# A change to a kernel

A Trainium2 kernel in Tile. Each change is traced through the code before it is run; then its result is given, and at the end why.

## The inputs

From the reference program:

~~~python
D_MODEL = 1024
BATCH = 1
SEQ = 512
DEPTH = 1
N_MEM = 256
D_FF = 2816
D_CONV = D_MODEL
CONV_WIDTH = 31
D_SGU = D_MODEL
SGU_GROUPS = 4
CHUNK = 128
X_HEADS = 4
X_HEAD_DIM = D_MODEL // X_HEADS
D_IN = 2 * D_CONV + 2 * D_SGU + 2 * D_MODEL
EPS_RMS = 1e-6
EPS_LN = 1e-5
kernel_name = "hybrid_conformer_gmlp_memxattn_block"
_drawn_inputs = setup_inputs
def setup_inputs(seed: int = 0) -> dict:
    key = jax.random.key(seed)
    ks = jax.random.split(key, 32)
    def dense(k, shape, fan_in):
        return jax.random.normal(k, shape, jnp.float32) * (fan_in ** -0.5)
    def gain(k, shape):
        return 1.0 + 0.02 * jax.random.normal(k, shape, jnp.float32)
    def small(k, shape):
        return 0.02 * jax.random.normal(k, shape, jnp.float32)
    L = DEPTH
    return {
        "x": jax.random.normal(ks[0], (BATCH, SEQ, D_MODEL), jnp.float32),
        "mem": jax.random.normal(ks[1], (BATCH, N_MEM, D_MODEL), jnp.float32),
        "ffn1_norm": gain(ks[2], (L, D_MODEL)),
        "ffn1_w_gu": dense(ks[3], (L, D_MODEL, 2 * D_FF), D_MODEL),
        "ffn1_w_down": dense(ks[4], (L, D_FF, D_MODEL), D_FF),
        "mix_norm": gain(ks[5], (L, D_MODEL)),
        "w_in": dense(ks[6], (L, D_MODEL, D_IN), D_MODEL),
        "b_in": small(ks[7], (L, D_IN)),
        "conv_w": dense(ks[8], (L, CONV_WIDTH, D_CONV), CONV_WIDTH),
        "conv_b": small(ks[9], (L, D_CONV)),
        "conv_ln_g": gain(ks[10], (L, D_CONV)),
        "conv_ln_b": small(ks[11], (L, D_CONV)),
        "w_a_out": dense(ks[12], (L, D_CONV, D_MODEL), D_CONV),
        "sgu_ln_g": gain(ks[13], (L, D_SGU)),
        "sgu_ln_b": small(ks[14], (L, D_SGU)),
        "sgu_w": dense(ks[15], (L, SGU_GROUPS, CHUNK, CHUNK), CHUNK),
        "sgu_b": gain(ks[16], (L, SGU_GROUPS, CHUNK)),
        "w_b_out": dense(ks[17], (L, D_SGU, D_MODEL), D_SGU),
        "w_out": dense(ks[18], (L, D_MODEL, D_MODEL), D_MODEL),
        "xattn_norm": gain(ks[19], (L, D_MODEL)),
        "mem_norm": gain(ks[20], (L, D_MODEL)),
        "w_q": dense(ks[21], (L, D_MODEL, D_MODEL), D_MODEL),
        "w_kv": dense(ks[22], (L, D_MODEL, 2 * D_MODEL), D_MODEL),
        "w_o": dense(ks[23], (L, D_MODEL, D_MODEL), D_MODEL),
        "ffn2_norm": gain(ks[24], (L, D_MODEL)),
        "ffn2_w_gu": dense(ks[25], (L, D_MODEL, 2 * D_FF), D_MODEL),
        "ffn2_w_down": dense(ks[26], (L, D_FF, D_MODEL), D_FF),
        "final_norm": gain(ks[27], (D_MODEL,)),
    }
def setup_inputs(seed=0):
    import zlib
    import numpy as np
    out = dict(_drawn_inputs(seed))
    spreads = {}
    factors = {'ffn1_norm': 6.219,
     'mix_norm': 4.545,
     'b_in': 4.824,
     'conv_b': 16.87,
     'conv_ln_g': 49.438,
     'conv_ln_b': 47.773,
     'sgu_ln_g': 21.979,
     'sgu_ln_b': 22.479,
     'sgu_b': 8.0,
     'xattn_norm': 8.0,
     'mem_norm': 8.0,
     'ffn2_norm': 24.282,
     'final_norm': 30.436}
    for name, (base, spread) in spreads.items():
        noise = np.random.default_rng([zlib.crc32(name.encode()), seed]).standard_normal(out[name].shape)
        drawn = base * np.exp(spread * noise) if base else spread * noise
        out[name] = __import__('jax').numpy.asarray(drawn.astype(out[name].dtype))
    for name, factor in factors.items():
        out[name] = (out[name] * factor).astype(out[name].dtype)
    return out
~~~

## The kernel

This version passes the check below. Parts that the changes do not touch are left out, as marked.

~~~python
import math
from collections import deque
from contextlib import ExitStack
import concourse.bass as bass
import concourse.tile as tile
from concourse import mybir
from concourse.masks import make_identity
from concourse._compat import with_exitstack
F32 = mybir.dt.float32
F32R = mybir.dt.float32r
AF = mybir.ActivationFunctionType
ALU = mybir.AluOpType
PSUM = bass.MemoryType.PSUM
P = 128
D = 1024
T = 512
NM = 256
DT = D // P
TT = T // P
MT = NM // P
DFF = 2816
FT = DFF // P
CW = 31
GROUPS = 4
GD = D // GROUPS
HEADS = 4
HD = D // HEADS
EPS_RMS = 1e-6
EPS_LN = 1e-5
HT2 = T // 2
NPL = 6
NPAIR = FT - NPL
CHUNKS = ((0, 2), (2, 4), (4, 6), (6, 8), (8, 11))
MM_US, SPLIT_US, OP_US = 0.65, 1.14, 0.66
VECS = [("ffn1_norm", 8), ("mix_norm", 8), ("xattn_norm", 8), ("mem_norm", 8), ("ffn2_norm", 8),
# ... lines 36 to 41 left out
NV = _o
VW = 416
@with_exitstack
def conformer_layer(ctx: ExitStack, tc: tile.TileContext, xT, memT, vecs, rows, w_gp1, w_gs1, w_dn1, w_in_f, w_in_t,
                    w_a, w_b, sgu_wT, w_out, w_q, w_k, w_v, w_o, w_gp2, w_gs2, w_dn2, outT):
    nc = tc.nc
    V, S, G, PE = nc.vector, nc.scalar, nc.gpsimd, nc.tensor
    const = ctx.enter_context(tc.tile_pool(name="const", bufs=1))
    per = ctx.enter_context(tc.tile_pool(name="per", bufs=1))
    ps = ctx.enter_context(tc.tile_pool(name="ps", bufs=6, space=PSUM))
    ps2 = ctx.enter_context(tc.tile_pool(name="ps2", bufs=2, space=PSUM))
    vec = const.tile([P, VW], F32, name="vec")
    h = const.tile([P, DT, T], F32, name="h")
    ident = const.tile([P, P], F32, name="ident")
    ones = const.tile([P, P], F32, name="ones")
    avg = const.tile([P, P], F32, name="avg")
    mhalf = vec[:, NV:NV + TT]
    make_identity(nc, ident)
    G.memset(ones, 1.0)
    G.memset(avg, 1.0 / D)
    G.memset(mhalf, -0.5)
    per.tile([P, 24], F32, name="fill")
    pool = {}
    evs = [7]
    def stage(stack, sizes, n_ev):
        for name in sizes:
            pool[name] = stack.enter_context(tc.tile_pool(name=name, bufs=1, reuse_waits="tile"))
        evs[0] = n_ev
    def col(name, i):
        return vec[:, VOFF[name] + i:VOFF[name] + i + 1]
    def ev(name, n=T, dt=F32):
        return pool["tmp"].tile([P, n], dt, tag="ev", name=name, bufs=evs[0])
    def wfetch(srcs, name):
        raw = pool["wpool"].tile([P, 1024], F32, tag="raw", name=name, bufs=4)
        n = 0
        for src in srcs:
            m = src.shape[1] * src.shape[2]
            nc.sync.dma_start(out=raw[:, n:n + m], in_=src.rearrange("p k c -> p (k c)"))
            n += m
        return raw[:, :n]
    def wsplit(raw, c, name):
        n = raw.shape[1]
        hi = pool["wpool"].tile([P, 1024], F32R, tag="whi", name=name + "h", bufs=3)[:, :n]
        lo = pool["wpool"].tile([P, 1024], F32R, tag="wlo", name=name + "l", bufs=3)[:, :n]
        S.copy(out=hi, in_=raw)
        V.tensor_tensor(out=lo, in0=raw, in1=hi.bitcast(F32), op=ALU.subtract)
        return hi.rearrange("p (k c) -> p k c", c=c), lo.rearrange("p (k c) -> p k c", c=c)
    def wload(src, name):
        return wsplit(wfetch([src], name), src.shape[2], name)
    def mm3(out, whi, wlo, ahi, alo, start, stop):
        PE.matmul(out, whi, ahi, start=start, stop=False)
        PE.matmul(out, whi, alo, start=False, stop=False)
        PE.matmul(out, wlo, ahi, start=False, stop=stop)
    soon, later = deque(), deque()
    room = [None]
    def spend(us):
        if room[0] is not None:
            room[0] = min(room[0], 4.0) - us
            while (soon or later) and room[0] > 0:
                steps = soon or later
                used = next(steps[0], None)
                if used is None:
                    steps.popleft()
                    continue
                room[0] -= used
                if steps is later and len(steps) > 1:
                    steps[0], steps[1] = steps[1], steps[0]
    def finish(steps):
        while steps:
            for _ in steps.popleft():
                pass
    def new_ps(name):
        return ps.tile([P, T], F32, tag="mm", name=name)
    def part(acc, wsrc, ahi, alo, k0, k1, name):
        nk = wsrc.shape[1]
        whi, wlo = wload(wsrc[:, k0:k1, :], f"{name}w{k0}")
        for k in range(k0, k1):
            mm3(acc, whi[:, k - k0, :], wlo[:, k - k0, :], ahi[k], alo[k], k == 0, k == nk - 1)
        spend(SPLIT_US - MM_US * (k1 - k0) * acc.shape[1] / T)
    def linear(wsrc, ahi, alo, name, n=T):
        nk = wsrc.shape[1]
        acc = new_ps(name)[:, :n]
        for k0 in range(0, nk, 8):
            part(acc, wsrc, ahi, alo, k0, min(nk, k0 + 8), name)
        return acc
    def linear_pair(wsrcs, ahi, alo, name):
        accs = [new_ps(f"{name}{i}") for i in range(2)]
        for k0 in range(0, DT, DT // 2):
            ks = slice(k0, k0 + DT // 2)
            whi, wlo = wsplit(wfetch([w[:, ks, :] for w in wsrcs], f"{name}w{k0}"), P, f"{name}w{k0}")
            for k in range(k0, k0 + DT // 2):
                for i in range(2):
                    c = i * DT // 2 + k - k0
                    mm3(accs[i], whi[:, c, :], wlo[:, c, :], ahi[k], alo[k], k == 0, k == DT - 1)
        return accs
    def linear_rows(wsrc, ahi, alo, ntok, name):
        nk = wsrc.shape[1]
        accs = [new_ps(f"{name}{t}") for t in range(ntok)]
        for k0 in range(0, nk, 2):
            whi, wlo = wload(wsrc[:, k0:k0 + 2, :], f"{name}w{k0}")
            for k in (k0, k0 + 1):
                for t in range(ntok):
                    a_h, a_l = ahi[k][:, t * P:(t + 1) * P], alo[k][:, t * P:(t + 1) * P]
                    PE.matmul(accs[t], a_h, whi[:, k - k0, :], start=k == 0, stop=False)
                    PE.matmul(accs[t], a_h, wlo[:, k - k0, :], start=False, stop=False)
                    PE.matmul(accs[t], a_l, whi[:, k - k0, :], start=False, stop=k == nk - 1)
            spend(SPLIT_US - MM_US * 2 * ntok)
        return accs
    def split(hi, lo, src):
        S.copy(out=hi, in_=src)
        V.tensor_tensor(out=lo, in0=src, in1=hi.bitcast(F32), op=ALU.subtract)
    def split_scaled(hi, lo, src, g):
        S.activation(hi, src, AF.Copy, scale=g)
        V.scalar_tensor_tensor(out=lo, in0=src, scalar=g, in1=hi.bitcast(F32), op0=ALU.mult, op1=ALU.subtract)
    def add_square(acc, src, first):
        if first:
            S.activation(acc, src, AF.Square)
        else:
            sq = ev("sq", acc.shape[1])
            S.activation(sq, src, AF.Square)
            V.tensor_tensor(out=acc, in0=acc, in1=sq, op=ALU.add)
    def pow_mhalf(ms, n, name):
        r = per.tile([P, TT], F32, tag="rcol", name=name, bufs=3)[:, :n]
        G.tensor_tensor(out=r, in0=ms, in1=mhalf[:, :n], op=ALU.pow)
        return r
    def rstat(accs, n, eps, name, copy=True):
        nt = n // P
        pc = ps2.tile([P, T], F32, tag="st", name=name + "c")[:, :nt]
        for t in range(nt):
            for i, acc in enumerate(accs):
                PE.matmul(pc[:, t:t + 1], acc[:, t * P:(t + 1) * P], avg[:, 0:1], start=i == 0, stop=i == len(accs) - 1)
        ms = per.tile([P, TT], F32, tag="ms", name=name + "m", bufs=2)[:, :nt]
        V.tensor_scalar(out=ms, in0=pc, scalar1=eps, scalar2=None, op0=ALU.add)
        rc = pow_mhalf(ms, nt, name + "r")
        dg = ev(name + "d", n)
        for t in range(nt):
            V.tensor_scalar(out=dg[:, t * P:(t + 1) * P], in0=ident, scalar1=rc[:, t:t + 1], scalar2=None, op0=ALU.mult)
        pb = ps2.tile([P, T], F32, tag="st", name=name + "b")[:, :n]
        PE.matmul(pb, ones, dg, start=True, stop=True)
        if not copy:
            return rc, pb
        rb = per.tile([P, n], F32, tag=f"rb{n}", name=name + "rb", bufs=1)
        S.copy(out=rb, in_=pb)
        return rc, rb
    def new_acc(name):
        return per.tile([P, T], F32, tag="acc", name=name, bufs=1)
    def slot(name, dt=F32):
        return pool["big"].tile([P, T], dt, tag="s", name=name, bufs=50)
    def pair(name):
        return slot(name + "h", F32R), slot(name + "l", F32R)
    def add_half(m, pd, ts=slice(0, T)):
        V.scalar_tensor_tensor(out=h[:, m, ts], in0=pd, scalar=0.5, in1=h[:, m, ts], op0=ALU.mult, op1=ALU.add)
    FFN_POOLS = ("xops", "wp", "wt", "wr", "wtt", "fp", "tmp")
    def raw2(name):
        return pool["wr"].tile([P, 2048], F32, tag="r", name=name, bufs=2)
    def tt(name):
        return pool["wtt"].tile([P, 1024], F32R, tag="t", name=name, bufs=8)
    def pt6(name, dt=F32R):
        return pool["wp"].tile([P, 1536], dt, tag="p", name=name, bufs=4)
    def t8(name):
        return pool["wt"].tile([P, 2048], F32, tag="t", name=name, bufs=1)
    def f4(name):
        return pool["fp"].tile([P, 2, T], F32R, tag="f", name=name, bufs=6)
    def b128(t):
        return t.rearrange("p (k c) -> p k c", c=P)
    def plain_x():
        his = [f4(f"xh{i}") for i in range(4)]
        los = [pt6(f"xl{i}") for i in range(3)]
        return [his[k // 2][:, k % 2, :] for k in range(DT)], [los[k // 3][:, k % 3 * T:(k % 3 + 1) * T] for k in range(DT)]
    def plain_split(raw, name, src=None):
        hi, lo = tt(name + "h"), tt(name + "l")
        if src is None:
            split(hi, lo, raw)
        else:
            S.copy(out=hi, in_=raw)
            S.activation(lo, raw, AF.Copy, scale=-1.0)
            G.dma_start(out=lo, in_=src, accum_op=ALU.add)
        return b128(hi), b128(lo)
    def plain_mm(accs, w, xh, xl, kh, ks, gu=(0, 1)):
        whi, wlo = w
        for i in gu:
            for k in ks:
                kk = kh * 4 + k
                mm3(accs[i], whi[:, i * 4 + k, :], wlo[:, i * 4 + k, :], xh[kk], xl[kk], kk == 0, kk == DT - 1)
    def plain_up(w_gp, j, xh, xl, by_dma):
        raw = raw2(f"pw{j}")
        nc.sync.dma_start(out=raw, in_=w_gp[j])
        accs = [new_ps(f"pl{j}{i}") for i in range(2)]
        for kh in range(2):
            s = slice(kh * 1024, (kh + 1) * 1024)
            w = plain_split(raw[:, s], f"pw{j}{kh}", w_gp[j][:, s] if by_dma else None)
            plain_mm(accs, w, xh, xl, kh, range(4))
        return accs
    def plain_f(accs, rb, fd, i):
        pg, pu = accs
        g1 = ev("g1")
        u1 = ev("u1")
        if rb is not None:
            V.tensor_tensor(out=g1, in0=pg, in1=rb, op=ALU.mult)
            S.activation(g1, g1, AF.Silu)
            V.tensor_tensor(out=u1, in0=pu, in1=rb, op=ALU.mult)
            V.tensor_tensor(out=u1, in0=g1, in1=u1, op=ALU.mult)
        else:
            S.activation(g1, pg, AF.Silu)
            V.tensor_tensor(out=u1, in0=pu, in1=g1, op=ALU.mult)
        split(fd[0][:, i, :], fd[1][:, i, :], u1)
    OPS = ("a11", "a21", "a12", "a22", "m7", "m6", "m5", "m3")
    def normed(g, rb, tf, pf):
        x, src = [], []
        for i in range(4):
            if i < 2:
                la, lb = tf[:, i * 1024:i * 1024 + T], tf[:, i * 1024 + T:(i + 1) * 1024]
            elif i == 2:
                la, lb = pf[:, :T], pf[:, T:1024]
            else:
                la, lb = pf[:, 1024:], ev("lb")
            for t, k in ((la, 2 * i), (lb, 2 * i + 1)):
                V.scalar_tensor_tensor(out=t, in0=h[:, k, :], scalar=col(g, k), in1=rb, op0=ALU.mult, op1=ALU.mult)
            hi, lo = (pool["xops"].tile([P, 8 * HT2], F32R, tag="x", name=f"x{c}{i}", bufs=8) for c in "hl")
            if i < 3:
                lab = tf[:, i * 1024:(i + 1) * 1024] if i < 2 else pf[:, :1024]
                split(hi[:, :1024], lo[:, :1024], lab)
            else:
                split(hi[:, :T], lo[:, :T], la)
                split(hi[:, T:1024], lo[:, T:1024], lb)
            x.append((hi, lo))
            src.append((la, lb))
        return x, src
    def operands(x, src):
        out = []
        for (hi, lo), (la, lb) in zip(x, src):
            a11, a21, a12, a22 = la[:, :HT2], la[:, HT2:], lb[:, :HT2], lb[:, HT2:]
            ma, mb = ev("ma"), ev("mb")
            m7, m6, s1, r = ma[:, :HT2], ma[:, HT2:], mb[:, :HT2], mb[:, HT2:]
            V.tensor_tensor(out=m7, in0=a11, in1=a21, op=ALU.subtract)
            V.tensor_tensor(out=s1, in0=a21, in1=a22, op=ALU.subtract)
            V.tensor_tensor(out=m6, in0=s1, in1=a11, op=ALU.subtract)
            V.tensor_tensor(out=r, in0=a12, in1=m6, op=ALU.add)
            split(hi[:, 4 * HT2:6 * HT2], lo[:, 4 * HT2:6 * HT2], ma)
            nh, nl = hi[:, 6 * HT2:], lo[:, 6 * HT2:]
            S.activation(nh, mb, AF.Copy, scale=-1.0)
            V.scalar_tensor_tensor(out=nl, in0=mb, scalar=-1.0, in1=nh.bitcast(F32), op0=ALU.mult, op1=ALU.subtract)
            out.append({n: (hi[:, c * HT2:(c + 1) * HT2], lo[:, c * HT2:(c + 1) * HT2]) for c, n in enumerate(OPS)})
        return out
    def strassen_w(src, name):
        raw = raw2(name)
        nc.sync.dma_start(out=raw, in_=src)
        ph, pl = pt6(name + "ph"), pt6(name + "pl")
        n = 1536
        S.copy(out=ph, in_=raw[:, :n])
# ... lines 292 to 310 left out
        return out
    def prod(bank, w, x, nm, start):
        wn, xn = nm
        whi, wlo = w[wn]
        for i in range(4):
            ahi, alo = x[i][xn]
            PE.matmul(bank, whi[:, i, :], ahi, start=start and i == 0, stop=False, skip_group_check=True)
            PE.matmul(bank, whi[:, i, :], alo, start=False, stop=False, skip_group_check=True)
            PE.matmul(bank, wlo[:, i, :], ahi, start=False, stop=i == 3, skip_group_check=True)
    def strassen_double(srcs, x, name):
        bx, by, bv, bz = (new_ps(name + c) for c in "xyvz")
        a, b, v, z = (ev(name + "s" + c) for c in "abvz")
        for i, src in enumerate(srcs):
# ... lines 324 to 335 left out
        S.copy(out=z, in_=bz)
# ... lines 337 to 341 left out
    def double_f(srcs, x, fd, name):
        c11, c21, n12, n22 = strassen_double(srcs, x, name)
        for half, (u, g) in enumerate(((c11, n12), (c21, n22))):
            S.activation(g, g, AF.Silu, scale=-1.0)
            V.tensor_tensor(out=u, in0=u, in1=g, op=ALU.mult)
            s = slice(half * HT2, (half + 1) * HT2)
            u3 = u.rearrange("p (i t) -> p i t", i=2)
            split(fd[0][:, :, s], fd[1][:, :, s], u3)
    def new_f(d):
        return f4(f"fh{d}"), f4(f"fl{d}")
    def down_w(w_dn, q, c0, c1, name):
        nk = (c1 - c0) * 2
        per_block = 1024 // (nk * P)
        raw = raw2(name)[:, :2 * nk * P]
# ... lines 356 to 365 left out
    def down_mm(out, w, fds, ks, ts=slice(0, T)):
        nk = 2 * len(fds)
        for k in ks:
            fh, fl = fds[k // 2]
            mm3(out, w[0][:, k, :], w[1][:, k, :], fh[:, k % 2, ts], fl[:, k % 2, ts], k == 0, k == nk - 1)
    def down(w_dn, ci, fs, done, last=None):
        c0, c1 = CHUNKS[ci]
        fds = [fs[d] for d in range(c0, c1)]
        nk = 2 * (c1 - c0)
        for q in range(DT // 2):
            w = down_w(w_dn, q, c0, c1, f"dn{ci}{q}")
            if last is not None and q == DT // 2 - 1:
                pd = new_ps(f"d{ci}{2 * q}")
                down_mm(pd, w[0], fds, range(nk))
                add_half(2 * q, pd)
                done(2 * q)
                last(w[1], fds, nk)
                continue
            pds = [new_ps(f"d{ci}{2 * q + i}") for i in range(2)]
            for ks in (range(0, nk - 2), range(nk - 2, nk)):
                for i in range(2):
                    down_mm(pds[i], w[i], fds, ks)
            for i in range(2):
                add_half(2 * q + i, pds[i])
                done(2 * q + i)
    def ffn(firsts, g, acc, nm, w_gp, w_gs, w_dn, done, last=None):
        tf, pf = t8("xf"), pt6("xg", F32)
        _, rb = rstat([acc], T, EPS_RMS, nm)
        x, src = normed(g, rb, tf, pf)
        xh, xl = ([x[k // 2][c][:, k % 2 * T:(k % 2 + 1) * T] for k in range(DT)] for c in range(2))
        fs = {0: new_f(0)}
        for j in range(2):
            plain_f(firsts[j], rb, fs[0], j)
        for j in range(2, NPL):
            if j % 2 == 0:
                fs[j // 2] = new_f(j // 2)
            plain_f(plain_up(w_gp, j, xh, xl, True), None, fs[j // 2], j % 2)
            if j == 2:
                ops = operands(x, src)
        after = {2: 0, 4: 1, 6: 2, 8: 3}
        if NPL // 2 - 1 in after:
            down(w_dn, after[NPL // 2 - 1], fs, lambda m: None)
        for d in range(NPL // 2, FT // 2):
            fs[d] = new_f(d)
            j = 2 * d - NPL
            double_f([w_gs[j], w_gs[j + 1]], ops, fs[d], f"s{d}")
            if d in after:
                down(w_dn, after[d], fs, lambda m: None)
        down(w_dn, len(CHUNKS) - 1, fs, done, last)
    with ExitStack() as stack:
        stage(stack, FFN_POOLS, 7)
        HF = DT // 2
        xh, xl = plain_x()
        raws = [raw2(f"first{j}") for j in range(2)]
        for k in range(DT):
            nc.sync.dma_start(out=h[:, k, :], in_=xT[:, k, :])
            if k == 0:
                nc.sync.dma_start(out=vec[:, :NV], in_=vecs)
            if k % 2 == 0:
                j, kh = k // 2 % 2, k // HF
                s = slice(kh * 1024, (kh + 1) * 1024)
                nc.sync.dma_start(out=raws[j][:, s], in_=w_gp1[j][:, s])
        firsts = [[new_ps(f"f{j}{i}") for i in range(2)] for j in range(2)]
        ws = {}
        for k in range(DT):
            split_scaled(xh[k], xl[k], h[:, k, :], col("ffn1_norm", k))
            kh, kk = k // HF, k % HF
            if kk < 2:
                ws[kk] = plain_split(raws[kk][:, kh * 1024:(kh + 1) * 1024], f"fw{kk}{kh}")
            if kk == 0:
                continue
            for j in range(2):
                plain_mm(firsts[j], ws[j], xh, xl, kh, (0, 1) if kk == 1 else (kk,))
        acc = new_acc("acc0")
        for k in range(DT):
            add_square(acc, h[:, k, :], k == 0)
        accs = [acc]
        def done1(m):
            if m == 0:
                accs[0] = new_acc("acc1")
            add_square(accs[0], h[:, m, :], m == 0)
        ffn(firsts, "ffn1_norm", acc, "n1", w_gp1, w_gs1, w_dn1, done1)
        acc = accs[0]
    middle = ctx.enter_context(ExitStack())
    stage(middle, ("wpool", "xp", "big", "tmp"), 5)
    xhi = pool["xp"].tile([P, DT, T], F32R, name="xhi")
    xlo = pool["xp"].tile([P, DT, T], F32R, name="xlo")
    xh = [xhi[:, k, :] for k in range(DT)]
    xl = [xlo[:, k, :] for k in range(DT)]
    def split_x(m, g):
        split_scaled(xhi[:, m, :], xlo[:, m, :], h[:, m, :], col(g, m))
    def prep(m, g, acc):
        split_x(m, g)
        add_square(acc, h[:, m, :], m == 0)
    mh, ml = [], []
    macc = per.tile([P, NM], F32, tag="macc", name="macc", bufs=1)
    def mem_operands(k0):
        raw = wfetch([memT[:, k0:k0 + HF, :]], f"mem{k0}")
        for k in range(HF):
            if k % 2 == 0:
                hi, lo = pair(f"m{k0 + k}")
            c = slice(k % 2 * NM, (k % 2 + 1) * NM)
            m = raw[:, k * NM:(k + 1) * NM]
            split_scaled(hi[:, c], lo[:, c], m, col("mem_norm", k0 + k))
            add_square(macc, m, k0 + k == 0)
            mh.append(hi[:, c])
            ml.append(lo[:, c])
    for k0 in range(0, DT, HF):
        mem_operands(k0)
    mrc, mrb = rstat([macc], NM, EPS_RMS, "nm")
    kts = []
    def key(m):
        if m % 2 == 0:
            kts.append(slot(f"kt{m}"))
        pk = linear(w_k[m], mh, ml, f"pk{m}", n=NM)
        V.tensor_tensor(out=kts[-1][:, m % 2 * NM:(m % 2 + 1) * NM], in0=pk, in1=mrb, op=ALU.mult)
        spend(OP_US / 2)
    for m in range(6):
        key(m)
        if m == 1:
            _, rb = rstat([acc], T, EPS_RMS, "n2")
            for k in range(DT):
                t = ev("xn")
                V.scalar_tensor_tensor(out=t, in0=h[:, k, :], scalar=col("mix_norm", k), in1=rb, op0=ALU.mult,
                                       op1=ALU.mult)
                split(xh[k], xl[k], t)
    csum = slot("csum")
    aps, cv, done = [], {}, []
    def conv(i):
        c = slot(f"cv{i}")
        cv[i] = c
        for back in range(CW):
            o, w = c[:, back:], col("conv_w", i * CW + CW - 1 - back)
            if back == 0:
                S.activation(o, aps[i], AF.Identity, scale=w, bias=col("conv_b", i))
            else:
                V.scalar_tensor_tensor(out=o, in0=aps[i][:, :T - back], scalar=w, in1=o, op0=ALU.mult, op1=ALU.add)
                yield OP_US
        done.append(c)
        if len(done) > 1:
            V.tensor_tensor(out=csum, in0=done[0] if len(done) == 2 else csum, in1=c, op=ALU.add)
        yield OP_US
    room[0] = 0
    for i in range(DT):
        pv = linear(w_in_f[i], xh, xl, f"av{i}")
        pg = linear(w_in_f[DT + i], xh, xl, f"ag{i}")
        g1 = ev("ag1")
        S.activation(g1, pg, AF.Sigmoid, bias=col("b_in", 8 + i))
        ap = slot(f"ap{i}")
        V.scalar_tensor_tensor(out=ap, in0=pv, scalar=col("b_in", i), in1=g1, op0=ALU.add, op1=ALU.mult)
        aps.append(ap)
        spend(OP_US)
        later.append(conv(i))
    wsr = slot("wsr")
    nc.gpsimd.dma_start(out=wsr, in_=sgu_wT.rearrange("s g t -> s (g t)"))
    wsr3 = wsr.rearrange("s (g t) -> s g t", g=GROUPS)
    G.affine_select(out=wsr3, in_=wsr3, compare_op=ALU.is_ge, fill=0.0, base=0, pattern=[[0, GROUPS], [1, P]],
                    channel_multiplier=-1)
    wsh, wsl = pair("ws")
    split(wsh, wsl, wsr)
    def row(i, half, name):
        t = slot(name)
        nc.gpsimd.dma_start(out=t, in_=rows[i:i + 1, half * T:(half + 1) * T].partition_broadcast(P))
        return t
    def token_major(which):
        out = [[None, None] for _ in range(TT)]
        for half in range(2):
            br = row(which, half, f"br{which}{half}")
            accs = linear_rows(w_in_t[2 * which + half], xh, xl, TT, f"r{which}{half}")
            for t in range(TT):
                o = slot(f"uv{which}{half}{t}")
                V.tensor_tensor(out=o, in0=accs[t], in1=br, op=ALU.add)
                S.activation(o, o, AF.Gelu_apprx_tanh)
                out[t][half] = o
            spend(TT * OP_US)
        return out
    vb = token_major(1)
    gr = [row(2, i, f"gr{i}") for i in range(2)]
    bb = [row(3, i, f"bb{i}") for i in range(2)]
    def norm_v():
        for t in range(TT):
            st = pool["tmp"].tile([P, 2, 6], F32, tag="st6", name="st", bufs=2)
            for half in range(2):
                V.bn_stats(out=st[:, half, :], in_=vb[t][half])
                yield OP_US
            mv = pool["tmp"].tile([P, 2], F32, tag="mv", name="mv", bufs=2)
            V.bn_aggr(out=mv, in_=st)
            va = pool["tmp"].tile([P, 1], F32, tag="va", name="va", bufs=2)
            V.tensor_scalar(out=va, in0=mv[:, 1:2], scalar1=EPS_LN, scalar2=None, op0=ALU.add)
            rs = pow_mhalf(va, 1, "rs")
            for half in range(2):
                V.scalar_tensor_tensor(out=vb[t][half], in0=vb[t][half], scalar=mv[:, 0:1], in1=gr[half],
                                       op0=ALU.subtract, op1=ALU.mult)
                yield OP_US
            for half in range(2):
                V.scalar_tensor_tensor(out=vb[t][half], in0=vb[t][half], scalar=rs, in1=bb[half], op0=ALU.mult,
                                       op1=ALU.add)
                yield OP_US
    soon.append(norm_v())
    ub = token_major(0)
    def split_v(half, t):
        vh, vl = pair("v")
        split(vh, vl, vb[t][half])
        spend(OP_US)
        return vh, vl
    def mix(half, t, vh, vl):
        pm = new_ps("pm")
        for g2 in range(2):
            gs = slice(g2 * GD, (g2 + 1) * GD)
            ws = slice((2 * half + g2) * P, (2 * half + g2 + 1) * P)
            mm3(pm[:, gs], wsh[:, ws], wsl[:, ws], vh[:, gs], vl[:, gs], True, True)
        for g2 in range(2):
            gs = slice(g2 * GD, (g2 + 1) * GD)
            V.scalar_tensor_tensor(out=ub[t][half][:, gs], in0=pm[:, gs], scalar=col("sgu_b", 2 * half + g2),
                                   in1=ub[t][half][:, gs], op0=ALU.add, op1=ALU.mult)
        spend(OP_US)
    obh, obl = [], []
    def transposed_u(k):
        pt = ps2.tile([P, T], F32, tag="st", name="pt")
        for t in range(TT):
            PE.transpose(pt[:, t * P:(t + 1) * P], ub[t][k // 4][:, (k % 4) * P:(k % 4 + 1) * P], ident)
        hi, lo = pair(f"ob{k}")
        split(hi, lo, pt)
        obh.append(hi)
        obl.append(lo)
        spend(OP_US)
    vts = [[None, None], [None, None]]
    def value(half):
        accs = linear_rows(w_v[half], mh, ml, MT, f"pv{half}")
        for t in range(MT):
            vts[t][half] = slot(f"vt{half}{t}")
            S.activation(vts[t][half], accs[t], AF.Copy, scale=mrc[:, t:t + 1])
    finish(soon)
    nv = split_v(0, 0)
    sgb = {}
    def gate_b(m):
        pg = linear(w_in_f[3 * DT + m], xh, xl, f"gb{m}")
        sgb[m] = slot(f"sgb{m}")
        S.activation(sgb[m], pg, AF.Sigmoid, bias=col("b_in", 24 + m))
    rest = [lambda m=m: key(m) for m in range(6, DT)] + [lambda m=m: gate_b(m) for m in range(DT - 2)]
    for m in range(DT):
        if m < len(rest):
            rest[m]()
        v = nv
# ... lines 610 to 618 left out
    for m in range(DT):
        py = linear(w_b[m], obh, obl, f"yb{m}")
        V.tensor_tensor(out=sgb[m], in0=py, in1=sgb[m], op=ALU.mult)
        spend(OP_US)
    def gate_a(m):
        pg = linear(w_in_f[2 * DT + m], xh, xl, f"ga{m}")
        g1 = slot(f"sga{m}")
        S.activation(g1, pg, AF.Sigmoid, bias=col("b_in", 16 + m))
        return g1
    finish(later)
    room[0] = None
    pmean = ps2.tile([P, T], F32, tag="st", name="pmean")
    PE.matmul(pmean, avg, csum, start=True, stop=True)
    mean = ev("mean")
    S.copy(out=mean, in_=pmean)
    csq = new_acc("csq")
    for i in range(DT):
        V.tensor_tensor(out=cv[i], in0=cv[i], in1=mean, op=ALU.subtract)
        add_square(csq, cv[i], i == 0)
    _, rln = rstat([csq], T, EPS_LN, "nc")
    sga = [gate_a(m) for m in range(DT)]
    for half in range(2):
        value(half)
    aah, aal = [], []
    for i in range(DT):
        V.tensor_tensor(out=cv[i], in0=cv[i], in1=rln, op=ALU.mult)
        y = ev("lny")
        S.activation(y, cv[i], AF.Identity, scale=col("conv_ln_g", i), bias=col("conv_ln_b", i))
        sg = ev("lns")
        S.activation(sg, y, AF.Sigmoid)
        V.tensor_tensor(out=y, in0=y, in1=sg, op=ALU.mult)
        hi, lo = pair(f"aa{i}")
        split(hi, lo, y)
        aah.append(hi)
        aal.append(lo)
    mgh, mgl = [], []
    py01 = linear_pair([w_a[0], w_a[1]], aah, aal, "ya")
    for m in range(DT):
        py = py01[m] if m < 2 else linear(w_a[m], aah, aal, f"ya{m}")
        g1 = ev("ga1")
        V.tensor_tensor(out=g1, in0=py, in1=sga[m], op=ALU.mult)
        V.tensor_tensor(out=g1, in0=g1, in1=sgb[m], op=ALU.add)
        hi, lo = pair(f"mg{m}")
        split(hi, lo, g1)
        mgh.append(hi)
        mgl.append(lo)
    for m in range(DT):
        po = linear(w_out[m], mgh, mgl, f"o{m}")
        if m == 0:
            acc = new_acc("acc2")
        V.tensor_tensor(out=h[:, m, :], in0=po, in1=h[:, m, :], op=ALU.add)
        prep(m, "xattn_norm", acc)
    rc, rb = rstat([acc], T, EPS_RMS, "n3")
    acc = new_acc("acc3")
    oh, ol = [], []
    scale = 1.0 / math.sqrt(HD)
    HT = HD // P
    kh, kl = [], []
    for i in range(DT // 2):
        hi, lo = pair(f"k{i}")
        split(hi, lo, kts[i])
        for c in (slice(0, NM), slice(NM, 2 * NM)):
            kh.append(hi[:, c])
            kl.append(lo[:, c])
    vh, vl = [[None, None], [None, None]], [[None, None], [None, None]]
    for half in range(2):
        for t in range(MT):
            vh[t][half], vl[t][half] = pair(f"vm{half}{t}")
            split(vh[t][half], vl[t][half], vts[t][half])
    def query(i):
        pq = linear(w_q[i], xh, xl, f"pq{i}")
        t = ev("qt")
        V.tensor_tensor(out=t, in0=pq, in1=rb, op=ALU.mult)
        hi, lo = pair(f"q{i}")
        split(hi, lo, t)
        return hi, lo
    def softmax(hd):
        out = []
        for t2 in range(0, TT, 2):
            sc = ps2.tile([P, 2, NM], F32, tag="st", name="sc")
            for u in range(2):
                ts = slice((t2 + u) * P, (t2 + u + 1) * P)
                for i in range(HT):
                    k = hd * HT + i
                    mm3(sc[:, u, :], q[k][0][:, ts], q[k][1][:, ts], kh[k], kl[k], i == 0, i == HT - 1)
            mx = pool["tmp"].tile([P, 4, 2], F32, tag="mx", name="mx", bufs=4)
            V.reduce_max(out=mx[:, 0, :], in_=sc, axis=mybir.AxisListType.X)
            V.tensor_scalar(out=mx[:, 1, :], in0=mx[:, 0, :], scalar1=-scale, scalar2=None, op0=ALU.mult)
            pr = slot("pr")
            for u in range(2):
                S.activation(pr[:, u * NM:(u + 1) * NM], sc[:, u, :], AF.Exp, scale=scale, bias=mx[:, 1, u:u + 1],
                             accum_out=mx[:, 2, u:u + 1])
            V.reciprocal(out=mx[:, 3, :], in_=mx[:, 2, :])
            for u in range(2):
                e = pr[:, u * NM:(u + 1) * NM]
                V.tensor_scalar(out=e, in0=e, scalar1=mx[:, 3, u:u + 1], scalar2=None, op0=ALU.mult)
                out.append(e)
        return out
    def transposed(pr):
        out = []
        for j in range(MT):
            pt = ps2.tile([P, T], F32, tag="st", name="ptt")
            for t in range(TT):
                PE.transpose(pt[:, t * P:(t + 1) * P], pr[t][:, j * P:(j + 1) * P], ident)
            hi, lo = pair("p")
            split(hi, lo, pt)
            out.append((hi, lo))
        return out
    def weighted(hd, p):
        for i in range(HT):
            k = hd * HT + i
            po = new_ps("po")
            kc = slice(k % 4 * P, (k % 4 + 1) * P)
            for j in range(MT):
                mm3(po, vh[j][k // 4][:, kc], vl[j][k // 4][:, kc], p[j][0], p[j][1], j == 0, j == MT - 1)
            hi, lo = pair(f"oo{k}")
            split(hi, lo, po)
            oh.append(hi)
            ol.append(lo)
    po = [None] * DT
    def attn_out(m, k0, k1):
        if k0 == 0:
            po[m] = new_ps(f"wo{m}")
        part(po[m], w_o[m], oh, ol, k0, k1, f"wo{m}")
        if k1 == DT:
            V.tensor_tensor(out=h[:, m, :], in0=po[m], in1=h[:, m, :], op=ALU.add)
            add_square(acc, h[:, m, :], m == 0)
    q = {}
    def fill(i):
        if i < DT:
            q[i] = query(i)
        elif i == DT:
            attn_out(0, 0, 4)
        else:
            attn_out(i - DT, 0, 6)
    for i in range(3):
        fill(i)
    for hd in range(HEADS):
        pr = softmax(hd)
        fill(2 * hd + 3)
        p = transposed(pr)
        fill(2 * hd + 4)
        weighted(hd, p)
    attn_out(0, 4, 6)
    attn_out(3, 0, 6)
    attn_out(0, 6, 8)
    for m in range(1, 4):
        attn_out(m, 6, 8)
    for m in range(4, DT):
        attn_out(m, 0, 8)
    _, rb = rstat([acc], T, EPS_RMS, "n4")
    middle.close()
    with ExitStack() as stack:
        stage(stack, FFN_POOLS, 7)
        xh, xl = plain_x()
        for k in range(DT):
            split_scaled(xh[k], xl[k], h[:, k, :], col("ffn2_norm", k))
        firsts = [plain_up(w_gp2, j, xh, xl, False) for j in range(2)]
        accs = [acc]
        def done2(m):
            if m == 0:
                accs[0] = new_acc("acc4")
            add_square(accs[0], h[:, m, :], m == 0)
            S.activation(h[:, m, :], h[:, m, :], AF.Copy, scale=col("final_norm", m))
        def last2(w, fds, nk):
            m = DT - 1
            for i in range(2):
# ... lines 786 to 790 left out
                S.activation(sq, h[:, m, ts], AF.Square)
                _, pb = rstat([accs[0][:, ts], sq], HT2, EPS_RMS, f"nf{i}", copy=False)
                S.activation(h[:, m, ts], h[:, m, ts], AF.Copy, scale=col("final_norm", m))
                for m0, m1 in ((0, 3), (3, 6), (6, DT)):
                    V.tensor_tensor(out=h[:, m0:m1, ts], in0=h[:, m0:m1, ts],
                                    in1=pb.unsqueeze(1).to_broadcast([P, m1 - m0, HT2]), op=ALU.mult)
                    nc.sync.dma_start(out=outT[:, m0:m1, ts], in_=h[:, m0:m1, ts])
        ffn(firsts, "ffn2_norm", acc, "n4", w_gp2, w_gs2, w_dn2, done2, last2)
def kernel(**inputs):
    import numpy as np
    import concourse.bacc as bacc
    from concourse.bass_utils import run_bass_kernel_spmd
    a = {k: np.asarray(v) for k, v in inputs.items()}
    def feat(v, n):
        return v.reshape(n, P).T
    def cols(w):
        k, n = w.shape
        return np.ascontiguousarray(w.reshape(k // P, P, n // P, P).transpose(2, 1, 0, 3))
    def wide(w):
        k, n = w.shape
        return np.ascontiguousarray(w.reshape(k // P, P, n // T, T).transpose(2, 1, 0, 3))
    def col_tiles(w):
        k, n = w.shape
        return w.reshape(k // P, P, n // P, P).transpose(1, 0, 2, 3)
    def plain_pairs(w):
        t = col_tiles(w)
        return np.ascontiguousarray(np.stack([
            np.stack([t[:, kh * 4:kh * 4 + 4, n] for kh in range(2) for n in (j, FT + j)], axis=1)
            .reshape(P, 2048) for j in range(NPL)]))
    def strassen_pairs(w):
        t = col_tiles(w)
        return np.ascontiguousarray(np.stack([
            np.stack([t[:, 0::2, FT + j], t[:, 1::2, FT + j], t[:, 1::2, j], t[:, 0::2, j]], axis=1).reshape(P, 2048)
            for j in range(NPL, FT)]))
    def down_pairs(w):
        t = col_tiles(w)
        return np.ascontiguousarray(np.stack([
            np.concatenate([t[:, 2 * c0:2 * c1, n].reshape(P, -1) for c0, c1 in CHUNKS for n in (2 * q, 2 * q + 1)], axis=1)
            for q in range(DT // 2)]))
    def tokT(x):
        n = x.shape[0]
        return np.ascontiguousarray(x.reshape(n, DT, P).transpose(2, 1, 0))
# ... lines 833 to 861 left out
    args = [nc.dram_tensor(n, v.shape, F32, kind="ExternalInput").ap() for n, v in arrays.items()]
    out = nc.dram_tensor("outT", [P, DT, T], F32, kind="ExternalOutput").ap()
# ... lines 864 to 869 left out
~~~

## The check

Each version is built for the chip and then run in the instruction-level simulator with its race detector on. The run must end, and the outputs must be finite and agree with the reference within bounds. A version can fail by a data race, a semaphore race, a deadlock, NaN or inf, wrong values, a read of memory that it has not written, or a refusal by the build. The simulator fills memory that was never written with NaN and refuses most reads of bytes that still belong to an earlier tile. Tile gives a tile its slot at its first write; tiles of one tag take their slots in the order in which the code first writes them, while other ready work may be reordered; a deadlock over slots is found when the kernel is built.

## Change 1, to the kernel above

~~~diff
--- before.py
+++ after.py
@@ -164,7 +164,7 @@
         r = per.tile([P, TT], F32, tag="rcol", name=name, bufs=3)[:, :n]
         G.tensor_tensor(out=r, in0=ms, in1=mhalf[:, :n], op=ALU.pow)
         return r
-    def rstat(accs, n, eps, name, copy=True):
+    def rstat_cols(accs, n, eps, name):
         nt = n // P
         pc = ps2.tile([P, T], F32, tag="st", name=name + "c")[:, :nt]
         for t in range(nt):
@@ -176,22 +176,28 @@
         dg = ev(name + "d", n)
         for t in range(nt):
             V.tensor_scalar(out=dg[:, t * P:(t + 1) * P], in0=ident, scalar1=rc[:, t:t + 1], scalar2=None, op0=ALU.mult)
+        return rc, dg
+    def rstat_rows(dg, n, name, copy=True):
         pb = ps2.tile([P, T], F32, tag="st", name=name + "b")[:, :n]
         PE.matmul(pb, ones, dg, start=True, stop=True)
         if not copy:
-            return rc, pb
+            return pb
         rb = per.tile([P, n], F32, tag=f"rb{n}", name=name + "rb", bufs=1)
         S.copy(out=rb, in_=pb)
-        return rc, rb
+        return rb
+    def rstat(accs, n, eps, name, copy=True):
+        rc, dg = rstat_cols(accs, n, eps, name)
+        return rc, rstat_rows(dg, n, name, copy)
     def new_acc(name):
         return per.tile([P, T], F32, tag="acc", name=name, bufs=1)
-    def slot(name, dt=F32):
-        return pool["big"].tile([P, T], dt, tag="s", name=name, bufs=50)
-    def pair(name):
-        return slot(name + "h", F32R), slot(name + "l", F32R)
+    SLOTS = {"big": 26, "late": 16, "mp": 8}
+    def slot(name, dt=F32, of="big"):
+        return pool[of].tile([P, T], dt, tag="s", name=name, bufs=SLOTS[of])
+    def pair(name, of="big"):
+        return slot(name + "h", F32R, of), slot(name + "l", F32R, of)
     def add_half(m, pd, ts=slice(0, T)):
         V.scalar_tensor_tensor(out=h[:, m, ts], in0=pd, scalar=0.5, in1=h[:, m, ts], op0=ALU.mult, op1=ALU.add)
-    FFN_POOLS = ("xops", "wp", "wt", "wr", "wtt", "fp", "tmp")
+    FFN_POOLS = ("xops", "wt", "wp", "wr", "wtt", "fp", "tmp")
     def raw2(name):
         return pool["wr"].tile([P, 2048], F32, tag="r", name=name, bufs=2)
     def tt(name):
@@ -223,7 +229,7 @@
             for k in ks:
                 kk = kh * 4 + k
                 mm3(accs[i], whi[:, i * 4 + k, :], wlo[:, i * 4 + k, :], xh[kk], xl[kk], kk == 0, kk == DT - 1)
-    def plain_up(w_gp, j, xh, xl, by_dma):
+    def plain_up(w_gp, j, xh, xl, by_dma, between=None):
         raw = raw2(f"pw{j}")
         nc.sync.dma_start(out=raw, in_=w_gp[j])
         accs = [new_ps(f"pl{j}{i}") for i in range(2)]
@@ -231,6 +237,8 @@
             s = slice(kh * 1024, (kh + 1) * 1024)
             w = plain_split(raw[:, s], f"pw{j}{kh}", w_gp[j][:, s] if by_dma else None)
             plain_mm(accs, w, xh, xl, kh, range(4))
+            if kh == 0 and between is not None:
+                between()
         return accs
     def plain_f(accs, rb, fd, i):
         pg, pu = accs
@@ -388,20 +396,21 @@
             for i in range(2):
                 add_half(2 * q + i, pds[i])
                 done(2 * q + i)
-    def ffn(firsts, g, acc, nm, w_gp, w_gs, w_dn, done, last=None):
+    def ffn(firsts, g, rb, w_gp, w_gs, w_dn, done, last=None):
         tf, pf = t8("xf"), pt6("xg", F32)
-        _, rb = rstat([acc], T, EPS_RMS, nm)
         x, src = normed(g, rb, tf, pf)
         xh, xl = ([x[k // 2][c][:, k % 2 * T:(k % 2 + 1) * T] for k in range(DT)] for c in range(2))
-        fs = {0: new_f(0)}
-        for j in range(2):
-            plain_f(firsts[j], rb, fs[0], j)
-        for j in range(2, NPL):
+        fs = {}
+        ops = None
+        for j in range(NPL):
             if j % 2 == 0:
                 fs[j // 2] = new_f(j // 2)
+            if j < len(firsts):
+                plain_f(firsts[j], rb, fs[j // 2], j % 2)
+                continue
+            if ops is None:
+                ops = operands(x, src)
             plain_f(plain_up(w_gp, j, xh, xl, True), None, fs[j // 2], j % 2)
-            if j == 2:
-                ops = operands(x, src)
         after = {2: 0, 4: 1, 6: 2, 8: 3}
         if NPL // 2 - 1 in after:
             down(w_dn, after[NPL // 2 - 1], fs, lambda m: None)
@@ -427,27 +436,33 @@
                 nc.sync.dma_start(out=raws[j][:, s], in_=w_gp1[j][:, s])
         firsts = [[new_ps(f"f{j}{i}") for i in range(2)] for j in range(2)]
         ws = {}
+        acc = new_acc("acc0")
         for k in range(DT):
             split_scaled(xh[k], xl[k], h[:, k, :], col("ffn1_norm", k))
+            if k < DT - 1:
+                add_square(acc, h[:, k, :], k == 0)
             kh, kk = k // HF, k % HF
             if kk < 2:
                 ws[kk] = plain_split(raws[kk][:, kh * 1024:(kh + 1) * 1024], f"fw{kk}{kh}")
             if kk == 0:
                 continue
+            if k == DT - 2:
+                add_square(acc, h[:, k + 1, :], False)
+                dg = rstat_cols([acc], T, EPS_RMS, "n1")[1]
             for j in range(2):
                 plain_mm(firsts[j], ws[j], xh, xl, kh, (0, 1) if kk == 1 else (kk,))
-        acc = new_acc("acc0")
-        for k in range(DT):
-            add_square(acc, h[:, k, :], k == 0)
+                if k == DT - 1 and j == 0:
+                    rb = rstat_rows(dg, T, "n1")
+        firsts.append(plain_up(w_gp1, 2, xh, xl, True))
         accs = [acc]
         def done1(m):
             if m == 0:
                 accs[0] = new_acc("acc1")
             add_square(accs[0], h[:, m, :], m == 0)
-        ffn(firsts, "ffn1_norm", acc, "n1", w_gp1, w_gs1, w_dn1, done1)
+        ffn(firsts, "ffn1_norm", rb, w_gp1, w_gs1, w_dn1, done1)
         acc = accs[0]
     middle = ctx.enter_context(ExitStack())
-    stage(middle, ("wpool", "xp", "big", "tmp"), 5)
+    stage(middle, ("wpool", "late", "mp", "xp", "big", "tmp"), 5)
     xhi = pool["xp"].tile([P, DT, T], F32R, name="xhi")
     xlo = pool["xp"].tile([P, DT, T], F32R, name="xlo")
     xh = [xhi[:, k, :] for k in range(DT)]
@@ -463,7 +478,7 @@
         raw = wfetch([memT[:, k0:k0 + HF, :]], f"mem{k0}")
         for k in range(HF):
             if k % 2 == 0:
-                hi, lo = pair(f"m{k0 + k}")
+                hi, lo = pair(f"m{k0 + k}", "mp")
             c = slice(k % 2 * NM, (k % 2 + 1) * NM)
             m = raw[:, k * NM:(k + 1) * NM]
             split_scaled(hi[:, c], lo[:, c], m, col("mem_norm", k0 + k))
@@ -533,7 +548,7 @@
             br = row(which, half, f"br{which}{half}")
             accs = linear_rows(w_in_t[2 * which + half], xh, xl, TT, f"r{which}{half}")
             for t in range(TT):
-                o = slot(f"uv{which}{half}{t}")
+                o = slot(f"uv{which}{half}{t}", of="late" if which else "big")
                 V.tensor_tensor(out=o, in0=accs[t], in1=br, op=ALU.add)
                 S.activation(o, o, AF.Gelu_apprx_tanh)
                 out[t][half] = o
@@ -600,7 +615,7 @@
     sgb = {}
     def gate_b(m):
         pg = linear(w_in_f[3 * DT + m], xh, xl, f"gb{m}")
-        sgb[m] = slot(f"sgb{m}")
+        sgb[m] = slot(f"sgb{m}", of="late")
         S.activation(sgb[m], pg, AF.Sigmoid, bias=col("b_in", 24 + m))
     rest = [lambda m=m: key(m) for m in range(6, DT)] + [lambda m=m: gate_b(m) for m in range(DT - 2)]
     for m in range(DT):
@@ -622,7 +637,7 @@
         spend(OP_US)
     def gate_a(m):
         pg = linear(w_in_f[2 * DT + m], xh, xl, f"ga{m}")
-        g1 = slot(f"sga{m}")
+        g1 = slot(f"sga{m}", of="late")
         S.activation(g1, pg, AF.Sigmoid, bias=col("b_in", 16 + m))
         return g1
     finish(later)
@@ -731,7 +746,7 @@
             kc = slice(k % 4 * P, (k % 4 + 1) * P)
             for j in range(MT):
                 mm3(po, vh[j][k // 4][:, kc], vl[j][k // 4][:, kc], p[j][0], p[j][1], j == 0, j == MT - 1)
-            hi, lo = pair(f"oo{k}")
+            hi, lo = pair(f"oo{k}", "late")
             split(hi, lo, po)
             oh.append(hi)
             ol.append(lo)
@@ -766,14 +781,16 @@
         attn_out(m, 6, 8)
     for m in range(4, DT):
         attn_out(m, 0, 8)
-    _, rb = rstat([acc], T, EPS_RMS, "n4")
     middle.close()
     with ExitStack() as stack:
         stage(stack, FFN_POOLS, 7)
         xh, xl = plain_x()
         for k in range(DT):
             split_scaled(xh[k], xl[k], h[:, k, :], col("ffn2_norm", k))
-        firsts = [plain_up(w_gp2, j, xh, xl, False) for j in range(2)]
+        stat = []
+        firsts = [plain_up(w_gp2, 0, xh, xl, False, lambda: stat.append(rstat_cols([acc], T, EPS_RMS, "n4")[1]))]
+        firsts.append(plain_up(w_gp2, 1, xh, xl, False, lambda: stat.append(rstat_rows(stat[0], T, "n4"))))
+        rb = stat[1]
         accs = [acc]
         def done2(m):
             if m == 0:
@@ -795,7 +812,7 @@
                     V.tensor_tensor(out=h[:, m0:m1, ts], in0=h[:, m0:m1, ts],
                                     in1=pb.unsqueeze(1).to_broadcast([P, m1 - m0, HT2]), op=ALU.mult)
                     nc.sync.dma_start(out=outT[:, m0:m1, ts], in_=h[:, m0:m1, ts])
-        ffn(firsts, "ffn2_norm", acc, "n4", w_gp2, w_gs2, w_dn2, done2, last2)
+        ffn(firsts, "ffn2_norm", rb, w_gp2, w_gs2, w_dn2, done2, last2)
 def kernel(**inputs):
     import numpy as np
     import concourse.bacc as bacc
~~~

### Trace

1. The hunks in order.
- `rstat` splits into `rstat_cols` (`pc` tag "st", `ms`, `rc`, `dg` tag "ev") and `rstat_rows` (`pb`, `rb`).
- `slot`/`pair` take `of`. One tag of 50 slots becomes "big" 26, "late" 16, "mp" 8.
- `FFN_POOLS` swaps "wt" and "wp": addresses only.
- `plain_up` gains the `between` hook after `kh == 0`.
- `ffn` takes `rb`, consumes `len(firsts)` pairs, and calls `operands` before the first remaining `plain_up`.
- FFN1 head: squares and statistics move into the `k` loop. A third entry of `firsts` touches PSUM tag "mm" (6), "r", and "wtt" tag "t".
- `stage(middle, ...)` adds two pools. The `m` pairs go to "mp". `vb`, `sgb`, `sga` and the `oo` pairs go to "late".
- `rstat` "n4" moves into FFN2's `plain_up` hooks.

2. Space. 26 + 16 + 8 = 50 slots of 512 × 4 = 2048 bytes, the same total as before. The slots are no longer interchangeable, so each pool needs its own count.

3. "mp". `mem_operands` runs twice, each with `k % 2 == 0` at k = 0 and 2. That is four pairs, 8 tiles in 8 slots, and no ninth tile asks.

4. FFN1 head. k = 0..5 add squares 0..5. At k = 6, `k < DT - 1` adds square 6, then `k == DT - 2` adds square 7 (kk = 2, so the `continue` is not taken). At k = 7 nothing is added. All eight are summed once before `rstat_cols`. `h[:, 7, :]` is written by the DMA loop above. `rb` is set at k = 7, j = 0. "st" has 2 slots, and `pc` is released by the `ms` write before `pb` is needed.

5. Six "mm" banks. `firsts` holds 4 + 2 = 6 accumulators against `bufs=6`. Their readers are in `plain_f`, behind `normed`. Does `normed` need a "mm" bank? It does not. It needs `pf = pt6("xg")`, the fourth of 4 "p" slots beside three `xl`, plus "xops" and one `ev`.

6. Tag "f". Four `xh` tiles plus `fs[0]` fill the 6 slots. `fs[1]` is written by `plain_f(firsts[2])`. The `xh` tiles are last read by the matmuls of `plain_up(w_gp1, 2, ...)`, which come earlier in the code and need only banks five and six, `raw2` (freed by the head's splits) and "t" slots. The third entry uses `split_scaled` operands without `rb`, and `plain_f(firsts[j], rb, ...)` supplies it, so the value is consistent. For j = 3, `plain_up` finds banks freed by `plain_f`.

7. FFN2 head. `dg` comes from the new "tmp" pool (7 slots) and is read in the next hook. `rb` (tag "rb512", one slot) replaces the "n3" `rb`, whose last reader `query(7)` lies earlier. With two firsts, `ops` is set at j = 2, before `double_f` uses it.

8. "late". `vb` takes 8 slots and `sgb` 8, which makes 16. `vb[t][half]` is last read by `split_v`. `sga` needs 8 more and is written after the `yb` loop, whose inputs come from `mix` and so after every `split_v`. The `oo` pairs, 16 tiles, come after `sga` and `sgb` die in the `mg` loop. They all stay live until `attn_out`, exactly 16 of 16.

9. "big", counted in write order. `kts` gains a tile at m = 0, 2, 4: 3 tiles, read only by `split(hi, lo, kts[i])` in attention. `ap0..ap7` live until each `conv(i)` ends. `cv{i}` lives until the `aa` loop. `csum` lives from the second finished conv until `pmean`. `wsh` and `wsl` live until the last `mix`.

10. Conv pace. `spend` pulls steps only while `room[0] > 0`. `linear` spends 1.14 − 0.65 × 8 = −4.06, adding 4.06 to a room capped at 4.0 beforehand. Once the queue is non-empty, the room drains to about zero each call, so one `linear` runs about 6 steps of 0.66. One conv has 31 steps, about 20.5 units, and eight need about 164. The `ap` loop offers 16 × 4.06 − 8 × 0.66 ≈ 60 units, some 3 convs. Each `token_major` offers 8 × (5.2 − 1.14) − 2 × 2.64 ≈ 27. `norm_v` in `soon` takes 24 × 0.66 ≈ 16 of the second. After `ub` the total is about 98, under 5 convs, with two in flight.

11. Count after `ub = token_major(0)`. With d convs finished and two in flight, conv tiles are (8 − d) `ap` + (d + 2) `cv` + `csum` = 11. Add `kts` 3, `wsh`/`wsl` 2 and `ub` 8, giving 24. `gr` and `bb` add 4 while `norm_v` runs, and `br` adds 1, giving 29 at the peak. Is that a cycle? `norm_v` starts in the first `spend` of `token_major(0)` and takes priority. Half 0 offers about 16 units, so it is done or nearly done by the time the first four `ub` tiles are written. At that point the count is 16 + 4 + 1 + 4 = 25, which fits. The `gr`/`bb` tiles then free, and half 1 ends at 24.

12. The mix loop. `nv = split_v(0, 0)` adds a "big" pair: 26. `rest[0]` is `key(6)`, which appends `kt6`: 27 against 26. What could release a slot? `kts`, `cv` and `csum` are read far later. `ub` is read by `mix` and `transposed_u`. The `v` pair and `wsh`/`wsl` are read by `mix`, later in the code. An `ap` frees only when its conv ends, and the next conv then takes a `cv` slot, so the 11 holds until fewer than two convs remain to start.

13. Can later code break the wait? `mix(0, 0)` writes no new "big" tile, so it could be reordered ahead and free the `v` pair. `kt6` would then take one slot, making 25 lasting tiles. Every further `v` pair needs two slots at once, since `mm3` reads `vh` and `vl`: 27. Relief must come from a finished conv. The next `cv` first write sits in the same tag order, so it retakes the freed slot.

14. `transposed_u` is worse. `obh`/`obl` collect 16 "big" tiles, and all must be live for `linear(w_b[0], obh, obl, ...)`, which contracts over all eight k into one accumulator. At that point `kts` holds 4, read only after `h` is updated through `w_out`. All started `cv` tiles are live until the `aa` loop, and each unfinished conv holds its `ap`, so conv tiles number at least 8, plus `csum`. The sum is 16 + 4 + 8 + 1 = 29.

15. Test of step 14. `PE.transpose` and `split` of each `ob` pair could be followed by its matmuls, but the pair is read for every m = 0..7, and only 6 "mm" banks exist. `yb6` needs a bank released by a finished `yb`, which needs `ob7` written while `ob0..ob6` still await `yb6`. So the 16 are live together. Could the 9 conv tiles leave first? `cv{i}` is released by the `aa` loop, which writes `aa` pairs of the same tag, first written after the `ob` tiles. `csum` alone may leave early, giving 28, still above 26. The cycle stands on every schedule.

16. Lines 610 to 618, which call `mix`, `split_v` and `transposed_u`, are left out. The printed diff does not touch `pair(f"ob{k}")`, so its default `of="big"` holds, and `linear` indexes `obh[k]` for all eight k.

17. Remaining places. The `aa` and `mg` pairs are also 16 "big" tiles each. `mg0` is written while all 16 `aa` and 4 `kts` live; `mg0..mg2` reach 26, and progress depends on the banks. This lies behind the earlier cycle.

18. Weighing. The FFN changes close on banks, slots and values. The "big" tag needs at least 28 live tiles by the `yb` loop and has 26, and it probably jams earlier at steps 12 and 13. A slot deadlock is found when the kernel is built, before any simulation. The forecast is a deadlock.

Verdict before the run: it deadlocks (chance of passing: 4 in 100).

### Result

The version deadlocked.

~~~text
DeadlockException: Deadlock detected!
Tile vl_5239 (needed by I-5241, InstTensorTensor from kernel.py::152) is waiting for a slot of tag 's' of pool 'big' (bufs=26); all of that tag's slots are held by ap6_4185, ap7_4265, csum_3645, cv0_3743, cv1_3830, cv2_3989, cv3_4256, cv4_4421, cv5_4933, kt0_3400, kt2_3515, kt4_3580, kt6_4955, ob0h_5198, ob0l_5199, uv000_4772, uv001_4775, uv002_4778, uv003_4781, uv010_4939, uv011_4942, uv012_4945, uv013_4948, vh_5238, wsh_4270, wsl_4271.
Tile pt_5363 (needed by I-5364, InstMatmult from kernel.py::601) is waiting for a slot of tag 'st' of pool 'ps2' (bufs=2); all of that tag's slots are held by pt_5251, pt_5309.
Tile yb1w0h_5524 (needed by I-5526, InstTensorCopy from kernel.py::86) is waiting for a slot of tag 'whi' of pool 'wpool' (bufs=3); all of that tag's slots are held by gb6w0h_5375, gb7w0h_5433, yb0w0h_5488.
Tile yb5w0_5671 (needed by I-5672, InstDMACopy from kernel.py::79) is waiting for a slot of tag 'raw' of pool 'wpool' (bufs=4); all of that tag's slots are held by yb1w0_5522, yb2w0_5559, yb3w0_5596, yb4w0_5633.
If the tiles on a line above must be live at the same time, raise bufs= for their tag or give some of them another tag.
  line 881, in kernel: with tile.TileContext(nc, schedule_with_timeline_sim=True) as tc:
~~~

## Trying a fix

Step 14 found it: `pair(f"ob{k}")` stays in "big". At `vl_5239`, the 26 slots hold 9 conv tiles, 4 `kt`, 8 `uv0`, `wsh`/`wsl`, `vh_5238` and `ob0h`/`ob0l`. Four `ob` pairs belong in "late", beside eight `sgb`; the 50-slot total stays.

~~~diff
--- before.py
+++ after.py
@@ -600,5 +600,5 @@
         for t in range(TT):
             PE.transpose(pt[:, t * P:(t + 1) * P], ub[t][k // 4][:, (k % 4) * P:(k % 4 + 1) * P], ident)
-        hi, lo = pair(f"ob{k}")
+        hi, lo = pair(f"ob{k}", "late" if k < 4 else "big")
         split(hi, lo, pt)
         obh.append(hi)
~~~

During mixing, "big" needs 9 conv, 4 `kt`, 8 `ub`, 2 `ws` and one `v` pair: 25. Later `ub` half 0 leaves and `ob4..ob7` enter: 9 + 4 + 4 + 8 = 25, with one slot for a starting `cv`. "late" ends at 8 `sgb` plus 8 `ob`, exactly 16, freed before `sga` needs them. The `aa`, `mg` and attention phases stay within 26 by count, though tightly. The left-out mix loop order is the main risk; a pass is likely. Chance of passing: 84 in 100.

The patched version passed the check.

The pass confirms that with `ob0` to `ob3` in "late" every slot wait of the build resolves, and that the simulated values agree; the patched version was not run on a chip. It cures the fault without added buffers or space. It gives up free slots in "late", which by count is full once eight `sgb` stand beside eight `ob` tiles. The try's "freed before `sga` needs them" holds only for the eight `ob` tiles: the `sgb` tiles are read in the `mg` loop, so eight `sga` take the `ob` slots beside them, again 16. The counts of 25 are hand counts that no run printed, and they rest in part on the left-out mix loop, as the forecast says of its order.

## Why change 1 failed

A tile waits until a slot of its own tag is released, and one tag's tiles are first written in code order; a free slot of another pool does not help. The rule comes from how Tile gives out slots. Before the change all these tiles drew on one tag with `bufs=50`, so slots that `vb`, `sgb` and `sga` did not hold served the `ob` pairs. The split kept the total but reserved 16 of them.

On a chip. The build stops while the instructions are being ordered, so no program exists and nothing reaches a chip.

The trace in hindsight. Steps 14 to 16 decided it and hold in their result: the `ob` pairs stay in "big", which cannot hold them beside the tiles read later. Step 12's "the 11 holds" is false: the message shows nine conv tiles, as `ap4` and `ap5` are gone while `cv6` and `cv7` hold no slot. So the next `cv` had not retaken a freed slot, as step 13 says it does, and step 13's "25 lasting tiles" is also false; 9 + 4 + 2 + 8 = 23 last, and the `ob0` pair and `vh` fill the 26. Step 12's "27 against 26" at `kt6` was not the stop, since `kt6` holds a slot. Step 10's pace was an estimate. Step 15's "`csum` alone may leave early" is false: the last read of `cv[i]` is the activation that writes `y`, an "ev" tile, so it needs no `aa` tile. Neither `csum` nor a `cv` can leave in time, though: `pmean` takes its "st" slot after all the `pt` tiles, so at least `ob0` to `ob6` must be written first, and 14 + 4 + 8 + 1 = 27 exceeds 26. Step 17 leaves out the four `vts` tiles, written by `value` before the `aa` loop: 16 + 4 + 4 = 24, so the `mg0` pair alone reaches 26, not `mg0..mg2`. The patched version passes with that stage unchanged; by count the remaining `ya` products need no further "big" slot, so the `aa` tiles can be released.

To carry over. When one slot tag is split into several smaller ones, count the tiles that must be live at once per new tag at each stage, including every tile left on the default pool and both halves of a hi/lo pair, and compare each peak with its `bufs`.
